# A change to a kernel

A Trainium2 kernel in raw Bass. Each change is traced through the code before it is run; then its result is given, and at the end why.

## The inputs

From the reference program:

~~~python
D_MODEL = 1024
BATCH = 1
SEQ = 256
DEPTH = 2
GRID_W = 64
CTX_LEN = 256
EPS = 1e-6
F32 = jnp.float32
MLA_HEADS = 4
MLA_Q_RANK = 256
MLA_KV_RANK = 128
MLA_NOPE = 64
MLA_ROPE = 32
MLA_V = 64
MLA_QK = MLA_NOPE + MLA_ROPE
Q_BLOCK = 128
ROPE_BASE = 10000.0
HG_HEADS = 4
HG_DK = 64
HG_DV = 64
ML_HEADS = 4
ML_DK = 64
ML_DV = 64
RT_HEADS = 4
RT_DK = 64
RT_DV = 64
CHUNK = 64
N_BRANCH = 4
BRANCH_W = 256
D_FF = 4 * D_MODEL
IN_SIZES = (
    MLA_Q_RANK, MLA_KV_RANK, MLA_ROPE,
    HG_HEADS * HG_DK, HG_HEADS * HG_DV, HG_HEADS * HG_DK, HG_HEADS * HG_DK, HG_HEADS * HG_DV,
    ML_HEADS * ML_DK, ML_HEADS * ML_DK, ML_HEADS * ML_DV, ML_HEADS * ML_DV, 4 * ML_HEADS,
    RT_HEADS * RT_DK, RT_HEADS * RT_DK, RT_HEADS * RT_DV, RT_HEADS * RT_DV,
    N_BRANCH * D_MODEL,
)
IN_WIDTH = sum(IN_SIZES)
kernel_name = 'hybrid_mla_hgrn2_mlstm_retention_dit'
~~~

The reference program's inputs, by name, type and shape:

~~~text
x: float32 [1, 256, 1024]
c: float32 [1, 1024]
ctx: float32 [1, 256, 1024]
c_ctx: float32 [1024]
w_mod: float32 [2, 1024, 6144]
b_mod: float32 [2, 6144]
norm1_g: float32 [2, 1024]
norm2_g: float32 [2, 1024]
w_in: float32 [2, 1024, 7856]
mla_qa_g: float32 [2, 256]
mla_kva_g: float32 [2, 128]
w_uq: float32 [2, 256, 384]
w_ukv: float32 [2, 128, 512]
mla_qn_g: float32 [2, 96]
mla_kn_g: float32 [2, 96]
hg_lb_raw: float32 [2, 256]
hg_norm_g: float32 [2, 64]
ml_gate_b: float32 [2, 16]
ml_norm_g: float32 [2, 64]
rt_decay_logit: float32 [2, 2, 4]
rt_norm_g: float32 [2, 64]
w_branch: float32 [2, 4, 256, 1024]
w_out: float32 [2, 1024, 1024]
w_ff1: float32 [2, 1024, 4096]
w_ff2: float32 [2, 4096, 1024]
~~~

## The kernel

This version passes the check below. Parts that the changes do not touch are left out, as marked.

~~~python
from contextlib import ExitStack
import concourse.bass as bass
from concourse import mybir
ALU = mybir.AluOpType
ACT = mybir.ActivationFunctionType
F32 = mybir.dt.float32
F32R = mybir.dt.float32r
BF16 = mybir.dt.bfloat16
U16 = mybir.dt.uint16
AX_X = mybir.AxisListType.X
P = 128
D = 1024
KD = D // P
LAT = 256
T = 512
# ... lines 16 to 23 left out
MERGES = [(l, n, m) for l in range(DEPTH) for n in (2 - 1, 2, 3, 0) for m in range(KD)]
SLOTS = 3
SLOT = KD * 256 + 2 * 256
# ... lines 27 to 33 left out
MLA, HG, ML, RT = range(4)
# ... lines 35 to 43 left out
    def up(self, event):
        self.count += 1
        self.events[event] = self.count
        return self.sem, 1
    def at(self, event):
        return self.sem, self.reached.get(event, 1)
def extra(l, stage, i):
# ... lines 51 to 54 left out
    if stage == "in":
        return [("mod", 0, 12 + IN_EXTRA.index(i))] if i in IN_EXTRA else []
    n, j = i
    return [("mod", 0, 16 + j)] if n == MLA else []
# ... lines 59 to 74 left out
HG_FILL = [(2, 3), (4, 5), (6,), (7,)]
ML_FILL = (5, 6, 7)
def rt_fill(l, n):
    return (n,) if l == 0 else (2 * n, 2 * n + 1)
PARTED = [("in", n) for n in ("hff", "hfb", "hv", "hg", "mq", "mk", "mv", "mo", "rq", "rk", "rv", "rg")]
# ... lines 80 to 85 stand in the diff
def part_product(l, part):
    kind, j = part[0], part[-1]
    if kind == "in":
        return j, l, 3 if j in VALUES else 1
    return ("wo", l, 2 * j + 1) if kind == "out" else ("gt", l, part[1], 2 * j + 1)
def before_part(l, part):
    n = PARTED.index(part) - 2
    if n >= 0:
        return part_product(l, PARTED[n])
    return part_product(l - 1, PARTED[n]) if l else None
def next_part(part):
    return PARTED[PARTED.index(part) + 1]
# ... lines 98 to 103 left out
def gate_blocks(l, n, js=range(4)):
    return [key for j in js for key in [("gate", l, n, j)] + extra(l, "gate", (n, j))]
def weight_plan():
    plan = []
    for l in range(DEPTH):
        for n in ("hff", "hfb", "hq", "hv", "hg", "mq", "mk", "mv", "mo", "rq", "rk", "rv", "rg"):
            plan += [("in", l, n)] + extra(l, "in", n)
        plan += gate_blocks(l, HG)
        plan += [("in", l, "kv"), ("in", l, "ql")] + gate_blocks(l, ML, [0]) + [("up", l)]
        plan += gate_blocks(l, ML, [1, 2, 3])
        for n in (RT, MLA):
# ... lines 115 to 137 left out
def build(nc, io, reached):
    with ExitStack() as ctx:
        def sb(name, cols, dt=F32):
            return ctx.enter_context(nc.sbuf_tensor(name, [P, cols], dt))
# ... lines 142 to 168 left out
        with ExitStack() as shared:
            H, OUT, ACC, arena, X, ring, crow = [shared.enter_context(nc.sbuf_tensor(name, [P, units * T], F32))
                                  for name, units in (("H", KD), ("OUT", 4), ("ACC", KD), ("arena", 45), ("X", KD),
                                                      ("ring", SLOTS * SLOT // T), ("crow", 4))]
        parts = ctx.enter_context(nc.sbuf_tensor("parts", [P, (3 * KD + 4 + 45 + SLOTS * SLOT // T + 4) * T], F32R))
        whi.append(parts[:, 88 * T:92 * T])
        crow = crow[:, :].rearrange("p (s k) -> p s k", s=2)
        X = X[:, :].rearrange("p (k t) -> p k t", k=KD)
        H = H[:, :].rearrange("p (k t) -> p k t", k=KD)
        ACC = ACC[:, :].rearrange("p (k t) -> p k t", k=KD)
        OUT = OUT[:, :].rearrange("p (n j t) -> p n j t", n=2, j=2)
# ... lines 180 to 201 left out
        def part(i, n):
            return parts[:, i * T:(i + n) * T]
        HID_HI, HID_LO = [part(i, 16).rearrange("p (m t) -> p m t", m=16) for i in (20, 36)]
        H_HI, H_LO = [part(i, KD).rearrange("p (k t) -> p k t", k=KD) for i in (52, 12)]
        W_PARTS = [(part(60, 4), part(8, 4)), (part(0, 4), part(4, 4))]
        NR = unit(8, KD).rearrange("p (k t) -> p k t", k=KD)
# ... lines 208 to 212 left out
        def ff_freed(l, f):
            return product.at(ff_product(l, 2)) if f == 2 else s_wlo.at((l, f, 1))
        M_HI, M_LO = [part(i, KD).rearrange("p (k t) -> p k t", k=KD) for i in (0, 65)]
        A_HI, A_LO = [part(i, KD).rearrange("p (k t) -> p k t", k=KD) for i in (44, 52)]
# ... lines 217 to 222 stand in the diff
            a = 73 * T + (place[part_key(l, part)] % SLOTS) * SLOT
            return parts[:, a:a + SLOT]
        LATE = unit(0, 4).rearrange("p (h t) -> p h t", h=HEADS)
        EARLY = unit(4, 4).rearrange("p (h t) -> p h t", h=HEADS)
# ... lines 227 to 231 left out
        HGT = unit(26, 2).rearrange("p (j t) -> p j t", j=2)
# ... lines 233 to 256 left out
        RG = unit(6, 2).rearrange("p (j t) -> p j t", j=2)
# ... lines 258 to 273 left out
        product = signal("product")
# ... lines 275 to 302 left out
        s_og = signal("branch_gated")
# ... lines 304 to 316 left out
        s_mh = signal("mixer_high")
        s_ml = signal("mixer_low")
# ... lines 319 to 334 left out
        def sources(key):
            kind, l = key[0], key[1]
            if kind == "mod" and key[1:] in MIXER_DOTS + DOTS:
                n = (MIXER_DOTS + DOTS).index(key[1:])
# ... lines 339 to 345 left out
            if kind == "gate":
# ... lines 347 to 360 left out
        for n, key in enumerate(plan):
            slot_count[n % SLOTS] += 16 * len(sources(key))
            ready.append(slot_count[n % SLOTS])
        def weights(pe, key, cols=None):
# ... lines 365 to 367 left out
        FW, BW = slice(0, 64), slice(64, P)
# ... lines 369 to 381 left out
        def _(pe):
            turn = [0]
            holder = {}
            def bank(name, fixed=None):
                b = ROTATING + fixed if fixed is not None else turn[0] % ROTATING
                turn[0] += fixed is None
                before = holder.get(b)
                if before is not None and frees:
                    sig, event = frees[before]
                    pe.wait_ge(*signals[sig].at(event))
                holder[b] = name
                new_banks[name] = b
                return PS[b]
            def dense(name, w, cols, rhs, kt, n, m=P):
                ps = bank(name)
                for k in range(kt):
                    last = pe.matmul(ps[0:m, 0:n], w[:, k, cols:cols + m], rhs[:, k, 0:n],
                                     start=(k == 0), stop=(k == kt - 1))
                last.then_inc(*product.up(name))
            def split(l, part):
# ... lines 402 to 405 left out
                return [w[:, 0:KD * c].rearrange("p (k c) -> p k c", k=KD) for w in (high_of(part), low_of(l, part))]
            def parted(key, l, part, j, x_hi, x_lo, n, first=None, m=P):
                w_hi, w_lo = split(l, part)
                ps = bank(key)
                c = slice(j * P, j * P + m)
                for k in range(KD):
                    if j == 0 and k % 4 == 0:
                        pe.wait_ge(*s_ml.at(("w", l, part, k // 4)))
                    if first:
                        pe.wait_ge(*s_ml.at((first, l, k)))
                    pe.matmul(ps[0:m, 0:n], w_hi[:, k, c], x_hi[:, k, 0:n], start=(k == 0), stop=False)
                    pe.matmul(ps[0:m, 0:n], w_hi[:, k, c], x_lo[:, k, 0:n], start=False, stop=False)
                    last = pe.matmul(ps[0:m, 0:n], w_lo[:, k, c], x_hi[:, k, 0:n], start=False, stop=(k == KD - 1))
                last.then_inc(*product.up(key))
            def value_step(l, name, j, k, ps):
                w_hi, w_lo = split(l, ("in", name))
                t = slice(j * P, (j + 1) * P)
                if j == 0 and k % 4 == 0:
                    pe.wait_ge(*s_ml.at(("w", l, ("in", name), k // 4)))
                pe.matmul(ps[:, 0:256], M_HI[:, k, t], w_hi[:, k, :], start=(k == 0), stop=False)
                pe.matmul(ps[:, 0:256], M_HI[:, k, t], w_lo[:, k, :], start=False, stop=False)
                last = pe.matmul(ps[:, 0:256], M_LO[:, k, t], w_hi[:, k, :], start=False, stop=(k == KD - 1))
# ... lines 428 to 441 left out
            def gate_products(l):
                new_last[("in", l, "mo")] = ("mgp", l)
                pe.wait_ge(*s_ml.at(("mg", l)))
# ... lines 445 to 499 left out
            def first_products(l):
# ... lines 501 to 503 left out
                for k in range(KD):
# ... lines 505 to 508 left out
                    for ps, name, j in tiles:
                        w_hi, w_lo = [w[:, k, j * P:(j + 1) * P] for w in split(l, ("in", name))]
                        if k % 4 == 0:
                            pe.wait_ge(*s_ml.at(("w", l, ("in", name), k // 4)))
                        pe.matmul(ps[:, :], w_hi, M_HI[:, k, :], start=(k == 0), stop=False)
                        pe.matmul(ps[:, :], w_lo, M_HI[:, k, :], start=False, stop=False)
# ... lines 515 to 517 left out
                    for ps, name, j in tiles:
                        w_hi = split(l, ("in", name))[0][:, k, j * P:(j + 1) * P]
                        last = pe.matmul(ps[:, :], w_hi, M_LO[:, k, :], start=False, stop=(k == KD - 1))
# ... lines 521 to 523 left out
            def norm_sum(l, w):
# ... lines 525 to 531 left out
                sums = [(s, slice(s * LAT, (s + 1) * LAT), bank(("ss", l, w, s), fixed=None if s else 0))
# ... lines 533 to 547 left out
            def merge(l, n, ms=range(KD)):
                nt = T if l == 0 else LAT
                last_round = 1 if l == 0 else 0
                for m in ms:
                    j, i = divmod(m, 2)
# ... lines 553 to 566 stand in the diff
                for j in range(2):
                    for i in range(2):
                        last = pe.transpose(ps[:, (2 * j + i) * P:(2 * j + i + 1) * P],
                                            RS[:, g, (2 * i + j) * P:(2 * i + j + 1) * P], tab("ident"))
                last.then_inc(*product.up(("ot", n, l, g)))
# ... lines 572 to 643 left out
            def hgrn_values(l):
# ... lines 645 to 648 left out
                for j in range(2):
                    ps = bank(("o", HG, l, j), fixed=j)
# ... lines 651 to 665 left out
                    last.then_inc(*product.up(("o", HG, l, j)))
# ... lines 667 to 673 left out
            def branch_sum(n, l, j):
# ... lines 675 to 677 left out
                for e in range(2):
                    r = slice(64 * e, 64 * e + 64)
                    last = pe.matmul(ps[r, 0:nt], tab("ones")[r, 0:64], SQ[r, j, 0:nt], start=True, stop=True)
                last.then_inc(*product.up(("os", n, l, j)))
            def mlstm_rows(l):
                pe.wait_ge(*s_lv.at(("before", l, 1, 3)))
# ... lines 684 to 696 left out
            def mlstm_scores(l, h):
                near, far = [slice(64 * x, 64 * x + 64) for x in (h % 2, 1 - h % 2)]
# ... lines 699 to 702 left out
                for i in range(2):
                    s = slice(i * P, (i + 1) * P)
# ... lines 705 to 715 left out
            def mlstm(l):
# ... lines 717 to 723 left out
                for h in range(HEADS):
# ... lines 725 to 732 left out
                    merge(l, HG, HG_FILL[h])
# ... lines 734 to 755 left out
            def retention_scores(l, j):
                for b in range(3 if l == 0 else 2):
                    pair = [bank(("rqk", l, 2 * j + e, b)) for e in range(2)]
                    q0 = LAT if b == 2 else 0
                    for i in range(2):
                        s = i if b == 0 else 2 + i
                        for e, ps in enumerate(pair):
                            r = slice(64 * e, 64 * e + 64)
# ... lines 764 to 767 left out
            def retention_values(l, j):
                pe.wait_ge(*s_rv.at(("prob", l, 2 * j + 1, 2 if l == 0 else 1)))
                ps = bank(("o", RT, l, j), fixed=j)
# ... lines 771 to 779 left out
                last.then_inc(*product.up(("o", RT, l, j)))
# ... lines 781 to 793 left out
            def mla_heads(l):
# ... lines 795 to 815 left out
                for h in range(HEADS):
                    dense(("aq", l, h), w, h * QK, AQL, 2, nt, m=QK)
# ... lines 818 to 861 left out
            def mla_output(l, j, g, n):
                pe.wait_ge(*s_aa.at(("pt", l, 2 * j + 1, g, 1)))
                ps = bank(("o", MLA, l, j), fixed=j) if g == 0 else PS[ROTATING + j]
# ... lines 865 to 883 left out
            def ff_multiply(l, f):
# ... lines 885 to 887 left out
                w_hi, w_lo = [w.rearrange("p (k c) -> p k c", k=kt) for w in ff_parts(l, f)]
                x_hi, x_lo = (H_HI, H_LO) if kind == "ff1" else (HID_HI, HID_LO)
                for j in range(width // P):
                    key = ff_product(l, f, j)
                    ps = bank(key)
                    c = slice(j * P, (j + 1) * P)
                    for k in range(kt):
# ... lines 895 to 898 left out
                        pe.matmul(ps[:, 0:nt], w_hi[:, k, c], x_hi[:, k, 0:nt], start=(k == 0), stop=False)
                        pe.matmul(ps[:, 0:nt], w_hi[:, k, c], x_lo[:, k, 0:nt], start=False, stop=False)
                        last = pe.matmul(ps[:, 0:nt], w_lo[:, k, c], x_hi[:, k, 0:nt], start=False, stop=(k == kt - 1))
                    last.then_inc(*product.up(key))
            def ff_first(l):
                nt = T if l == 0 else LAT
                tiles = [(f, j, bank(ff_product(l, f, j))) for f in range(2) for j in range(2)]
                for k in range(KD):
                    pe.wait_ge(*s_h.at(("h", l, 1, k)))
                    for f, j, ps in tiles:
                        w_hi, w_lo = [w.rearrange("p (k c) -> p k c", k=KD)[:, k, j * P:(j + 1) * P] for w in ff_parts(l, f)]
                        if j == 0 and k % 4 == 0:
                            pe.wait_ge(*s_wlo.at((l, f, k // 4)))
                        pe.matmul(ps[:, 0:nt], w_hi, H_HI[:, k, 0:nt], start=(k == 0), stop=False)
                        pe.matmul(ps[:, 0:nt], w_lo, H_HI[:, k, 0:nt], start=False, stop=False)
                    pe.wait_ge(*s_hl.at(("hl", l, k)))
                    for f, j, ps in tiles:
                        w_hi = ff_parts(l, f)[0].rearrange("p (k c) -> p k c", k=KD)[:, k, j * P:(j + 1) * P]
                        last = pe.matmul(ps[:, 0:nt], w_hi, H_LO[:, k, 0:nt], start=False, stop=(k == KD - 1))
# ... lines 918 to 920 left out
            for l in range(DEPTH):
# ... lines 922 to 946 left out
                for j in range(2):
                    proj(l, "rg", j)
                    if j == 0:
                        for i in range(2):
                            branch_sum(HG, l, i)
                merge(l, HG, [0, 1])
# ... lines 953 to 965 left out
                for j in range(2):
                    branch_sum(RT, l, j)
                for n, (h, g) in enumerate(work):
# ... lines 969 to 971 left out
                    merge(l, RT, rt_fill(l, n))
# ... lines 973 to 976 left out
                merge(l, MLA)
# ... lines 978 to 990 left out
        def _(sp):
            def load(n):
                key = plan[n]
                if n >= SLOTS and blocks_last:
                    last = blocks_last[plan[n - SLOTS]]
                    before = plan[n - SLOTS]
                    user = s_wlo if before[0] in ("ff1", "ff2") and last[0] in range(DEPTH) else product
                    if before[0] == "mod" and before[1:] in MIXER_DOTS + DOTS:
# ... lines 999 to 1020 left out
            def load_home(b):
                n = MIXER_DOTS.index((0, b)) * 2048
# ... lines 1023 to 1027 left out
            for n in range(3, len(plan)):
                load(n)
                if plan[n][0] == "gate" and plan[n][2:] == (HG, 1):
                    l = plan[n][1]
                    sp.wait_ge(*product.at(("o", HG, l, 1)))
# ... lines 1033 to 1039 left out
                if plan[n] == ("in", 1, "hq"):
                    for i, ks in enumerate((slice(0, 6), slice(6, KD))):
                        sp.wait_ge(*s_x.at(("x", 0, 1, ks.stop - 1)))
                        sp.dma_start(io["spill"][:, ks], X[:, ks, 0:LAT]).then_inc(s_spill[i].sem, 16)
                if plan[n][0] == "gate" and plan[n][2:] == (RT, 2):
                    l = plan[n][1]
                    sp.wait_ge(*s_og.at(("og", RT, l, 1)))
# ... lines 1047 to 1050 left out
                if plan[n][0] == "up":
                    sp.wait_ge(*s_og.at(("og", HG, plan[n][1], 1)))
                    sp.dma_start(unit(27)[0:QK], io["tables_mla"]).then_inc(s_atab.sem, 16)
            for ks in (slice(0, 4), slice(4, 7), slice(7, KD)):
# ... lines 1055 to 1058 left out
        def _(act):
            def square(l, w, k):
# ... lines 1061 to 1063 left out
                if l > 0 or w > 0:
                    x = (l if w else l - 1, 0 if w else 1, k)
                    if k == KD - 1:
                        for s in range(n // LAT):
                            a = slice(s * LAT, (s + 1) * LAT)
# ... lines 1069 to 1075 left out
            def norm(l, w):
# ... lines 1077 to 1092 left out
                for s in range(1 if l == 0 and w == 0 else n // LAT):
                    ps = read(act, ("ss", l, w, s))
                    freed(("ss", l, w, s), "squares", ("ln", l, w, s))
                    a = slice(0, n) if l == 0 and w == 0 else slice(s * LAT, (s + 1) * LAT)
# ... lines 1097 to 1104 left out
                high, raw = (H_HI, NR) if w else (M_HI, ACC)
                for k in range(KD):
                    for s in range(n // LAT):
# ... lines 1108 to 1111 left out
                        a = slice(s * LAT, (s + 1) * LAT)
                        last = act.activation(high[:, k, a], raw[:, k, a], ACT.Identity, bias=shift[:, k, s:s + 1])
# ... lines 1114 to 1118 left out
            def first_rows(i):
# ... lines 1120 to 1123 left out
                act.activation(SQ[:, 0, 256 * (i % 2):256 * (i % 2) + 256], ps[:, 0:256], ACT.Copy)\
# ... lines 1125 to 1132 left out
            def modulation_rows(pack):
                act.wait_ge(*product.at(pack_end(pack)))
                if PACKS.index(pack):
                    act.wait_ge(*product.at(("mcol", PACKS[PACKS.index(pack) - 1])))
                freed(("mrow", pack), "modulation_rows", ("row", pack))
                act.activation(mrow, PS[ROTATING + 1][:, 0:256], ACT.Copy).then_inc(*s_row.up(("row", pack)))
            def part_high(l, part):
                before = before_part(l, part) if part in PARTED else None
                if before:
                    act.wait_ge(*product.at(before))
                if (l, part) == (1, PARTED[1]):
                    act.wait_ge(*s_dot.at(("mod",) + DOTS[-1]))
                raw = weights(act, part_key(l, part))
                hi = high_of(part)
                a, b = IN_COLS[part[1]] if part[0] == "in" else (0, 256)
                h = KD * (b - a) // 2
# ... lines 1149 to 1154 stand in the diff
                    for d, (rows, t) in enumerate(((FW, BW), (BW, FW))):
                        ps = read(act, ("hl", l, 64, d, j))
                        freed(("hl", l, 64, d, j), "hgrn_cross", ("x64", l, d, j))
                        o = PT[l][rows].rearrange("p h c t -> p (h c) t")[:, 8 * j:8 * j + 8, t]
                        act.activation(o, ps[rows, :].rearrange("p (x t) -> p x t", x=8), ACT.Copy)\
                            .then_inc(*s_hx.up(("x64", l, d, j)))
            def gate_high(l):
                raw = weights(act, ("in", l, "mo"))[:, 2048:2048 + KD * 16].rearrange("p (k c) -> p k c", k=KD)
                act.activation(MG_W[:, :, 0:16], raw, ACT.Copy).then_inc(*s_mh.up(("mg", l)))
            def gate_rows(l):
                ps = read(act, ("mgp", l))
                freed(("mgp", l), "projected_scalar", ("mgc", l))
                act.activation(SG[0:32, 0, :], ps[0:32, :], ACT.Copy).then_inc(*s_pa.up(("mgc", l)))
            def merged_high(l, ks):
                nt = T if l == 0 else LAT
                for k in ks:
                    act.wait_ge(*s_ma.at(("acc", l, MLA, k)))
                    act.activation(A_HI[:, k, 0:nt], ACC[:, k, 0:nt], ACT.Copy, scale=0.5).then_inc(*s_mh.up(("a", l, k)))
            def split_high(l, f):
# ... lines 1174 to 1177 left out
                raw = weights(act, ff_block(l, f))
                for x in range(2):
                    a = slice(1024 * x, 1024 * (x + 1))
                    act.activation(ff_parts(l, f)[0][:, a], raw[:, a], ACT.Copy).then_inc(*s_whi.up((l, f, x)))
# ... lines 1182 to 1193 left out
            def evac(l, name, j):
# ... lines 1195 to 1211 left out
                elif name == "mq":
                    ps = read(act, key)
                    last = act.activation(LQ[:, j, 0:nt], ps[:, 0:nt], ACT.Copy)
                elif name == "mk":
                    ps = read(act, key)
                    last = act.activation(LK[:, j, :], ps[:, :], ACT.Copy, scale=HD ** -0.5)
# ... lines 1218 to 1227 left out
            def hgrn_cross(l):
                n = T if l == 0 else LAT
                for j in range(2):
                    for d in range(2):
# ... lines 1232 to 1235 left out
                        act.activation(o, i, ACT.Copy).then_inc(*s_hx.up(("x128", l, j, d)))
                part_high(l, ("in", "rq"))
                for h in range(HEADS):
                    ps = read(act, ("h256", l, h))
                    freed(("h256", l, h), "hgrn_cross", ("x256", l, h))
                    act.activation(XP2[:, h, :], ps[:, :], ACT.Copy).then_inc(*s_hx.up(("x256", l, h)))
            def branch_features(n, l):
# ... lines 1243 to 1247 left out
                if n == HG:
                    part_high(l, ("gate", HG, 0))
# ... lines 1250 to 1270 left out
            def merge(l, n, ms=range(KD)):
                nt = T if l == 0 else LAT
                for m in ms:
                    if m % 2 == 0:
                        part_high(l, next_part(("gate", n, m // 2)))
                    ps = read(act, ("gt", l, n, m))
                    freed(("gt", l, n, m), "merge_gate", ("sg", l, n, m))
                    i = MERGES.index((l, n, m))
                    if i >= 3:
                        before = MERGES[i - 3]
                        act.wait_ge(*(s_mv.at(("mp", *before)) if before[1] == HG else s_ma.at(("acc", *before))))
                    act.activation(SG[:, i % 3, 0:nt], ps[:, 0:nt], ACT.Tanh, scale=0.5).then_inc(*s_sg.up(("sg", l, n, m)))
                    if n == MLA and m >= 2:
# ... lines 1284 to 1298 left out
            def swap_halves(l):
                act.wait_ge(*s_pa.at(("mk", l, 1)))
                for o, i in ((LQ2, LQ[:, :, 0:LAT]), (LK2, LK[:, :, LAT:T])):
                    for x in range(2):
                        a, b = slice(64 * x, 64 * x + 64), slice(64 - 64 * x, P - 64 * x)
                        last = act.activation(o[a], i[b], ACT.Copy)
                last.then_inc(*s_la.up(("swapped", l)))
            def mlstm(l):
# ... lines 1307 to 1312 left out
                for h in range(HEADS):
# ... lines 1314 to 1317 left out
                    merge(l, HG, HG_FILL[h])
# ... lines 1319 to 1331 left out
            def mla_keys(l):
                act.wait_ge(*s_og.at(("og", HG, l, 1)))
                ps = read(act, ("kv", l, 0))
                act.activation(AKV, ps[:, :], ACT.Copy).then_inc(*s_aa.up(("kvc", l)))
                freed(("kv", l, 0), "mla_scalar", ("kvsq", l))
                act.activation(SQ[:, 0, :], ps[:, :], ACT.Square).then_inc(*s_aa.up(("kvsq", l)))
            def mla_latents(l):
                nt = T if l == 0 else LAT
                last_round = 1 if l == 0 else 0
                for j in range(2):
                    ps = read(act, ("ql", l, j))
                    act.activation(AQL[:, j, 0:nt], ps[:, 0:nt], ACT.Copy).then_inc(*s_aa.up(("qlc", l, j)))
# ... lines 1344 to 1347 left out
                act.wait_ge(*s_og.at(("og", ML, l, last_round)))
                ps = read(act, ("kv", l, 1))
                freed(("kv", l, 1), "mla_scalar", ("rope", l, 3))
                for h in range(HEADS):
                    act.activation(AK[64:96, h, :], ps[0:32, :], ACT.Copy).then_inc(*s_aa.up(("rope", l, h)))
# ... lines 1353 to 1406 left out
            def mla_turned(l, h, g, n):
                s0 = 0 if g == 0 else 2
                for i in range(2):
# ... lines 1410 to 1414 left out
                    act.activation(APT[n % 4][:, s0:4, i * P:(i + 1) * P],
                                   ps[:, :].rearrange("p (s t) -> p s t", s=4)[:, s0:4, :], ACT.Copy)\
# ... lines 1417 to 1423 left out
            for l in range(DEPTH):
# ... lines 1425 to 1451 left out
                for name, j in FILL[128]:
                    evac(l, name, j)
                part_high(l, ("in", "rk"))
                gate_rows(l)
                mlstm_gates(l)
# ... lines 1457 to 1462 stand in the diff
                merge(l, HG, [0, 1])
                mlstm(l)
                part_high(l, ("in", "ql"))
                branch_tokens(l)
                mla_keys(l)
                part_high(l, ("gate", ML, 0))
                mla_latents(l)
                mla_head_norms(l)
                merge(l, ML, ML_FILL)
# ... lines 1472 to 1477 stand in the diff
                    mla_turned(l, h, g, n)
                    merge(l, RT, rt_fill(l, n))
                for j in range(2):
# ... lines 1481 to 1486 stand in the diff
                merged_high(l, [KD - 2, KD - 1])
                norm(l, 1)
                split_high(l, 2)
                for f in range(FF_STEPS):
# ... lines 1491 to 1503 left out
        def _(dve):
            def norm(l, w):
# ... lines 1506 to 1514 left out
                raw = NR if w else ACC
                for k in range(KD):
                    if l == 0 and w == 0 and k and k % 2 == 0:
                        first_modulation(k // 2)
                    for s in range(n // LAT):
                        a = slice(s * LAT, (s + 1) * LAT)
# ... lines 1521 to 1524 left out
                        last = dve.scalar_tensor_tensor(out=raw[:, k, a], in0=X[:, k, a], scalar=coefv[:, l, w, k, s:s + 1],
# ... lines 1526 to 1533 left out
            def input_low(l, w, k):
                n = T if (w == 0 or l == 0) else LAT
                raw, high, low = (NR, H_HI, H_LO) if w else (ACC, M_HI, M_LO)
# ... lines 1537 to 1539 left out
                for s in range(n // LAT):
                    a = slice(s * LAT, (s + 1) * LAT)
                    last = dve.scalar_tensor_tensor(out=low[:, k, a], in0=raw[:, k, a],
                                                    scalar=modv[:, l, 24 * w + k, s:s + 1], in1=high[:, k, a],
                                                    op0=ALU.add, op1=ALU.subtract)
# ... lines 1545 to 1552 left out
            def part_low(l, part):
                i = place[part_key(l, part)]
                raw = ring[:, (i % SLOTS) * SLOT:(i % SLOTS + 1) * SLOT]
                hi, lo = high_of(part), low_of(l, part)
                a, b = IN_COLS[part[1]] if part[0] == "in" else (0, 256)
                h = KD * (b - a) // 2
                for x in range(2):
# ... lines 1560 to 1565 stand in the diff
                dve.wait_ge(*s_mh.at(("mg", l)))
                dve.tensor_tensor(MG_W[:, :, 16:32], raw, MG_W[:, :, 0:16], ALU.subtract).then_inc(*s_ml.up(("mg", l)))
            def merged_low(l, ks):
                nt = T if l == 0 else LAT
                for k in ks:
                    dve.wait_ge(*s_mh.at(("a", l, k)))
                    dve.scalar_tensor_tensor(out=A_LO[:, k, 0:nt], in0=ACC[:, k, 0:nt], scalar=0.5, in1=A_HI[:, k, 0:nt],
                                             op0=ALU.mult, op1=ALU.subtract)\
                        .then_inc(*s_ml.up(("a", l, k)))
            def split_low(l, f):
                i = place[ff_block(l, f)]
                raw = ring[:, (i % SLOTS) * SLOT:(i % SLOTS + 1) * SLOT]
                hi, lo = ff_parts(l, f)
                for x in range(2):
                    a = slice(1024 * x, 1024 * (x + 1))
                    dve.wait_ge(*s_whi.at((l, f, x)))
                    dve.tensor_tensor(lo[:, a], raw[:, a], hi[:, a], ALU.subtract).then_inc(*s_wlo.up((l, f, x)))
                new_last[ff_block(l, f)] = ff_product(l, f) if f == 2 else (l, f, 1)
            def hidden(l, m):
# ... lines 1585 to 1587 left out
                dve.tensor_tensor(HID_LO[:, m % 16, 0:nt], SG[:, m % 3, 0:nt], HID_HI[:, m % 16, 0:nt], ALU.subtract)\
                    .then_inc(*s_f2.up(("hid", l, m)))
            def first_modulation(i):
# ... lines 1591 to 1597 left out
                k = slice(2 * i, 2 * i + 2)
# ... lines 1599 to 1627 left out
            def dot(key):
# ... lines 1629 to 1633 left out
                for j in range(2):
                    for s in range(sides):
                        if s + 1 < sides and (l, b, j) != DOTS[0] + (0,):
                            dve.wait_ge(*s_dot.at(("scratch", l, b, 0) if j else
                                                  ("scratch",) + DOTS[DOTS.index((l, b)) - 1] + (1,)))
# ... lines 1639 to 1648 left out
            def dot_sums(l, b, n):
                sides = dot_sides(l, b)
                dve.wait_ge(*s_dot.at(("mod", l, b + n - 1)))
                m = slice(2 * b, 2 * b + 2 * n)
# ... lines 1653 to 1663 left out
            def modulation(pack):
# ... lines 1665 to 1667 left out
                m = slice(2 * b, 2 * b + 2 * n)
# ... lines 1669 to 1713 left out
            def hgrn_place(l, L):
# ... lines 1715 to 1724 left out
                i = LEVELS.index(L)
# ... lines 1726 to 1758 left out
            def gate_product(l, L):
                f = F_AT[L].rearrange("p h (b two) -> p h b two", two=2)
                if L > 1:
                    dve.wait_ge(*s_hd.at(("gate", l, L)))
                    dve.wait_ge(*s_hd.at(("ctxearly" if l else "early", l, L)))
                dve.tensor_tensor(F_AT[2 * L], f[:, :, :, 0], f[:, :, :, 1], ALU.mult).then_inc(*s_hd.up(("gate", l, 2 * L)))
            def decay(l, L):
                dve.wait_ge(*product.at(("h128", l, 1, 1) if L == 128 else ("hl", l, L, 1, 1 - l)))
                if L > 1:
                    dve.wait_ge(*s_hd.at(("gate", l, L)))
                for tile, side in ((LATE, "late"), (EARLY, "early")):
                    dve.wait_ge(*s_hd.at((side, l, L)))
                    rows = slice(0, P) if l == 0 or L < 128 else FW if tile is LATE else BW
# ... lines 1772 to 1778 left out
            def branch_features(n, l):
                nt = T if l == 0 else LAT
                gain = prm(l, {HG: "hgn", RT: "rtn"}[n])
                gate, name = {HG: (HGT, "hg"), RT: (RG, "rg")}[n]
# ... lines 1783 to 1787 left out
                        .then_inc(*s_ov.up(("on", n, l, j)))
                if n == HG:
                    part_low(l, ("gate", n, 0))
                for j in range(2):
                    dve.wait_ge(*s_ov.at(("on", n, l, j)))
# ... lines 1793 to 1798 stand in the diff
                    dve.wait_ge(*s_oa.at(("osq", ML, l, g)))
                    dve.tensor_reduce(bsum[:, g, :], SQ[:, g, :].rearrange("p (x f) -> p x f", f=HD), AX_X, ALU.add)\
                        .then_inc(*s_ov.up(("sum", ML, l, g)))
                for g in rounds:
                    dve.wait_ge(*s_oa.at(("ort", ML, l, g)))
# ... lines 1804 to 1811 left out
                part_low(l, ("gate", ML, 0))
                for g in rounds:
                    a = slice(g * LAT, (g + 1) * LAT)
                    dve.wait_ge(*s_pa.at(("mo", l, 1)))
                    ps = read(dve, ("ot", ML, l, g))
                    freed(("ot", ML, l, g), "branch_gated", ("og", ML, l, g))
                    for j in range(2):
                        last = dve.scalar_tensor_tensor(out=OUT[:, ML % 2, j, a], in0=ps[:, j * 256:(j + 1) * 256],
                                                        scalar=prm(l, "mln"), in1=LO[:, j, a], op0=ALU.mult, op1=ALU.mult)
                    last.then_inc(*s_og.up(("og", ML, l, g)))
            def merge(l, n, ms=range(KD)):
                nt = T if l == 0 else LAT
                for m in ms:
                    if m % 2 == 0:
                        part_low(l, next_part(("gate", n, m // 2)))
                    dve.wait_ge(*s_sg.at(("sg", l, n, m)))
                    ps = read(dve, ("br", l, n, m))
                    freed(("br", l, n, m), "merge_product", ("mp", l, n, m))
                    g = SG[:, MERGES.index((l, n, m)) % 3, 0:nt]
                    dve.scalar_tensor_tensor(out=ACC[:, m, 0:nt] if n == HG else g, in0=g, scalar=1.0, in1=ps[:, 0:nt],
                                             op0=ALU.add, op1=ALU.mult)\
                        .then_inc(*s_mv.up(("mp", l, n, m)))
                    if n == MLA and m >= 2:
                        merged_low(l, [m - 2])
            def mlstm_gates(l):
# ... lines 1837 to 1843 left out
                dve.scalar_tensor_tensor(out=logf.rearrange("p s d h -> p (s d h)"),
                                         in0=logf.rearrange("p s d h -> p (s d h)"), scalar=0.0,
                                         in1=gtmp2.rearrange("p s d h -> p (s d h)"), op0=ALU.min, op1=ALU.subtract)\
                    .then_inc(*s_lv.up(("logf", l)))
                for d, seq in ((0, (2, 3, 0, 1)), (1, (3, 2, 1, 0))):
                    dve.wait_ge(*s_lv.at(("logf", l)))
                    last = dve.tensor_copy(lbefore[:, seq[1], d, :], logf[:, seq[0], d, :])
                    for i in (1, 2):
                        last.then_inc(*s_lv.up(("before", l, d, i)))
                        dve.wait_ge(*s_lv.at(("before", l, d, i)))
                        last = dve.tensor_tensor(lbefore[:, seq[i + 1], d, :], lbefore[:, seq[i], d, :],
                                                 logf[:, seq[i], d, :], ALU.add)
                    last.then_inc(*s_lv.up(("before", l, d, 3)))
            def mlstm_columns(l):
# ... lines 1858 to 1864 left out
                dve.tensor_tensor(gp, g[:, :, :, 0, :], f, ALU.subtract).then_inc(*s_lv.up(("cols", l, 0)))
            def mlstm_rows(l):
                rows = slice(0, 64)
                dve.wait_ge(*s_ov.at(("on", HG, l, 1)))
# ... lines 1869 to 1885 left out
            def mlstm(l):
                nt = T if l == 0 else LAT
                nb = 6 if l == 0 else 4
                for h in range(HEADS):
                    for d in range(2):
# ... lines 1891 to 1894 left out
                        for b in range(nb):
                            s, q0 = (b, 0) if b < 4 else (b - 2, LAT)
                            last = dve.tensor_scalar(LE[d][:, b, :], ps[:, q0:q0 + LAT],
                                                     GP[:, s, 32 * d + h:32 * d + h + 1], 0.0, ALU.subtract, ALU.max)
# ... lines 1899 to 1909 left out
                    merge(l, HG, HG_FILL[h])
# ... lines 1911 to 1935 left out
            def retention_decays():
                for l in range(DEPTH):
                    dve.wait_ge(*s_la.at(("rln", l)))
                    dve.scalar_tensor_tensor(out=sm[:, 8 * l:8 * l + 8], in0=sm[:, 8 * l:8 * l + 8], scalar=0.0,
                                             in1=sm[:, 32 + 8 * l:40 + 8 * l], op0=ALU.min, op1=ALU.subtract)\
# ... lines 1941 to 2040 left out
            def residual(l, product_key, event):
# ... lines 2042 to 2046 left out
                for s in range(nt // LAT):
                    a = slice(s * LAT, (s + 1) * LAT)
# ... lines 2049 to 2062 left out
            dve.tensor_tensor(lbt[:, 0:4], prm(1, "lb"), prm(0, "lb"), ALU.subtract).then_inc(*s_mod.up("lbdiff"))
# ... lines 2064 to 2069 left out
            for l in range(DEPTH):
# ... lines 2071 to 2125 left out
                branch_features(HG, l)
                mlstm_rows(l)
                merge(l, HG, [0])
                if l == 0:
                    mixer_dot(15)
                merge(l, HG, [1])
# ... lines 2132 to 2140 left out
                branch_features(RT, l)
                for n, (h, g) in enumerate(work):
# ... lines 2143 to 2146 left out
                        dve.reciprocal(asum[:, 0:g + 1], asum[:, 0:g + 1]).then_inc(*s_av.up(("asum", l)))
                    merge(l, RT, rt_fill(l, n))
                for j in range(2):
                    dve.wait_ge(*product.at(("ao", l, j, nt // LAT - 1)))
                    dve.wait_ge(*s_oa.at(("rb", l, j)))
# ... lines 2152 to 2157 stand in the diff
                    if m in (0, 2, 4):
                        part_low(l, ("out", 1 + m // 2))
                    if m == 0:
                        dve.wait_ge(s_xr.sem, 16 * (l + 1))
                    if m == KD - 1:
# ... lines 2163 to 2196 left out
        def _(pool):
            def merge(l, n, ms=range(KD)):
                nt = T if l == 0 else LAT
                for m in ms:
                    pool.wait_ge(*s_mv.at(("mp", l, n, m)))
                    before = MERGES[MERGES.index((l, n, m)) - KD]
                    if before[1] != HG:
                        pool.wait_ge(*s_ma.at(("acc", *before)))
                    pool.tensor_tensor(ACC[:, m, 0:nt], ACC[:, m, 0:nt], SG[:, MERGES.index((l, n, m)) % 3, 0:nt], ALU.add)\
# ... lines 2206 to 2244 left out
            for l in range(DEPTH):
# ... lines 2246 to 2253 left out
                merge(l, RT)
                merge(l, MLA)
                for m in range(32):
                    hidden(l, m)
        new = {name: s.events for name, s in signals.items()}
# ... lines 2259 to 2308 left out
def kernel(x, c, ctx, c_ctx, w_mod, b_mod, norm1_g, norm2_g, w_in, mla_qa_g, mla_kva_g, w_uq, w_ukv,
# ... lines 2310 to 2370 left out
    def program(reached):
        nc = bacc.Bacc("TRN2", target_bir_lowering=False, num_devices=1, dynamic_dma_scratch_size=1024)
        io = {n: nc.dram_tensor(f"in_{n}", a.shape, mb.dt.from_np(a.dtype), kind="ExternalInput").ap()
              for n, a in arrays.items()}
# ... lines 2375 to 2381 left out
    r = run_bass_kernel_spmd(nc, [{f"in_{n}": a for n, a in arrays.items()}], core_ids=[0])
    out = r.results[0]["out_0"]
    return np.ascontiguousarray(out.transpose(2, 1, 0).reshape(1, LAT, D))
~~~

## The check

Each version is built for the chip and then run in the instruction-level simulator with its race detector on. The run must end, and the outputs must be finite and agree with the reference within bounds. A version can fail by a data race, a semaphore race, a deadlock, NaN or inf, wrong values, a read of memory that it has not written, or a refusal by the build. The simulator fills memory that was never written with NaN and refuses most reads of bytes that still belong to an earlier tile. The race detector takes semaphore waits and drains, with what follows from them, as order. Queue order serves between TensorE's matmuls and transposes, except in the row-tile case below; on another engine it does not order a compute instruction's write after an earlier compute instruction's read, whatever the distance. It also counts as data races, when nothing orders them, two engines on one PSUM bank and 32-partition quadrant, reads included; two matmuls from different row tiles of one tiling mode into one bank and quadrant; and two Pool instructions in which different Q7 cores both read or both write the same 16 partitions, the cores being counted from each operand's start partition. A wait on an engine's compute instruction covers its earlier compute instructions. Most reads of SBUF or PSUM bytes last written under another tensor's name are refused, padding included.

## Change 1, to the kernel above

~~~diff
--- before.py
+++ after.py
@@ -80,6 +80,8 @@
 PARTED += [("gate", HG, j) for j in range(4)] + [("in", "kv"), ("in", "ql")]
 PARTED += [("gate", n, j) for n in (ML, RT, MLA) for j in range(4)] + [("out", b) for b in range(4)]
 VALUES = ("hv", "mv", "rv")
+OUT_HIGH = {HG: 12, RT: 8, MLA: 17}
+BRANCH_HIGH = {HG: 14, RT: 10, MLA: 10}
 FF_STEPS = 4 * KD
 def part_key(l, part):
     return (part[0], l) + part[1:]
@@ -217,6 +219,16 @@
         HQ_HI = part(52, 4)
         MG_W = part(64, 1)[:, 128:384].rearrange("p (k c) -> p k c", k=KD)
         XR = unit(0, KD).rearrange("p (k t) -> p k t", k=KD)
+        def branch_high(n, j):
+            return part(BRANCH_HIGH[n] + j % 2, 1).rearrange("p (k c) -> p k c", k=2)
+        def branch_low(l, n, j):
+            return low_of(l, ("gate", n, j))[:, 2048:2560].rearrange("p (k c) -> p k c", k=2)
+        def branch_before(n, j):
+            i = PARTED.index(("gate", n, j)) - 2
+            before = PARTED[i]
+            return before[1:] if before[0] == "gate" and before[1] in OUT_HIGH else None
+        OUT_HI = {n: part(i, 2).rearrange("p (j t) -> p j t", j=2) for n, i in OUT_HIGH.items()}
+        OUT_LO = {n: part(8 + 2 * (n % 2), 2).rearrange("p (j t) -> p j t", j=2) for n in OUT_HIGH}
         def high_of(part):
             return HQ_HI if part == ("in", "hq") else whi[PARTED.index(part) % 2]
         def low_of(l, part):
@@ -553,14 +565,32 @@
                     slot = weights(pe, ("gate", l, n, j))
                     wb = slot[:, 2048:2560].rearrange("p (k c) -> p k c", k=2)
                     parted(("gt", l, n, m), l, ("gate", n, j), i, M_HI, M_LO, nt)
-                    if m == 0:
-                        pe.wait_ge(*s_og.at(("og", n, l, last_round if n == ML else 1)))
-                    dense(("br", l, n, m), wb, i * P, OUT[:, n % 2], 2, nt)
+                    if n in OUT_HIGH:
+                        branch_parted(l, n, j, i, nt)
+                    else:
+                        if m == 0:
+                            pe.wait_ge(*s_og.at(("og", n, l, last_round)))
+                        dense(("br", l, n, m), wb, i * P, OUT[:, n % 2], 2, nt)
                     if i:
                         new_last[("gate", l, n, j)] = ("br", l, n, m)
                     else:
                         for key in extra(l, "gate", (n, j)):
                             modulation(key)
+            def branch_parted(l, n, j, i, nt):
+                w_hi, w_lo = branch_high(n, j), branch_low(l, n, j)
+                x_hi, x_lo = OUT_HI[n], OUT_LO[n]
+                key = ("br", l, n, 2 * j + i)
+                ps = bank(key)
+                c = slice(i * P, (i + 1) * P)
+                if i == 0:
+                    pe.wait_ge(*s_ml.at(("branch", l, n, j)))
+                for k in range(2):
+                    if i + j == 0:
+                        pe.wait_ge(*s_ml.at(("out", l, n, k)))
+                    pe.matmul(ps[:, 0:nt], w_hi[:, k, c], x_hi[:, k, 0:nt], start=(k == 0), stop=False)
+                    pe.matmul(ps[:, 0:nt], w_hi[:, k, c], x_lo[:, k, 0:nt], start=False, stop=False)
+                    last = pe.matmul(ps[:, 0:nt], w_lo[:, k, c], x_hi[:, k, 0:nt], start=False, stop=(k == 1))
+                last.then_inc(*product.up(key))
             def branch_turn(n, l, g):
                 pe.wait_ge(*s_ov.at(("on", n, l, g)))
                 ps = bank(("ot", n, l, g))
@@ -1149,6 +1179,17 @@
                 for x in range(2):
                     act.activation(hi[:, h * x:h * (x + 1)], raw[:, h * x:h * (x + 1)], ACT.Copy)\
                         .then_inc(*s_mh.up(("w", l, part, x)))
+                if part[0] == "gate" and part[1] in OUT_HIGH:
+                    n, j = part[1:]
+                    if branch_before(n, j):
+                        act.wait_ge(*product.at(("br", l, branch_before(n, j)[0], 2 * branch_before(n, j)[1] + 1)))
+                    act.activation(branch_high(n, j), raw[:, 2048:2560].rearrange("p (k c) -> p k c", k=2), ACT.Copy)\
+                        .then_inc(*s_mh.up(("branch", l, n, j)))
+            def out_high(n, l):
+                nt = T if l == 0 else LAT
+                for j in range(2):
+                    act.wait_ge(*s_og.at(("og", n, l, j)))
+                    act.activation(OUT_HI[n][:, j, 0:nt], OUT[:, n % 2, j, 0:nt], ACT.Copy).then_inc(*s_mh.up(("out", l, n, j)))
             def hgrn_halves(l):
                 act.wait_ge(*s_hp.at(("pt", l, 32, 1, 1 - l)))
                 for j in range(2 if l == 0 else 1):
@@ -1457,6 +1498,7 @@
                 part_high(l, ("in", "rv"))
                 part_high(l, ("in", "rg"))
                 branch_features(HG, l)
+                out_high(HG, l)
                 for j in range(2):
                     evac(l, "rg", j)
                 swap_halves(l)
@@ -1472,6 +1514,7 @@
                 branch_features(RT, l)
                 work = work_of(l)
                 mla_exp(l, *work[0], 0)
+                out_high(RT, l)
                 for n, (h, g) in enumerate(work):
                     if n + 1 < len(work):
                         mla_exp(l, *work[n + 1], n + 1)
@@ -1481,6 +1524,7 @@
                     ps = read(act, ("rb", l, j))
                     freed(("rb", l, j), "branch_raw", ("rb", l, j))
                     act.activation(RS[:, j, 0:nt], ps[:, 0:nt], ACT.Copy).then_inc(*s_oa.up(("rb", l, j)))
+                out_high(MLA, l)
                 merge(l, MLA)
                 if l == 0:
                     modulation_rows(PACKS[0])
@@ -1560,6 +1604,17 @@
                     c = slice(h * x, h * (x + 1))
                     dve.wait_ge(*s_mh.at(("w", l, part, x)))
                     dve.tensor_tensor(lo[:, c], raw[:, c], hi[:, c], ALU.subtract).then_inc(*s_ml.up(("w", l, part, x)))
+                if part[0] == "gate" and part[1] in OUT_HIGH:
+                    n, j = part[1:]
+                    dve.wait_ge(*s_mh.at(("branch", l, n, j)))
+                    dve.tensor_tensor(branch_low(l, n, j), raw[:, 2048:2560].rearrange("p (k c) -> p k c", k=2),
+                                      branch_high(n, j), ALU.subtract).then_inc(*s_ml.up(("branch", l, n, j)))
+            def out_low(n, l):
+                nt = T if l == 0 else LAT
+                for j in range(2):
+                    dve.wait_ge(*s_mh.at(("out", l, n, j)))
+                    dve.tensor_tensor(OUT_LO[n][:, j, 0:nt], OUT[:, n % 2, j, 0:nt], OUT_HI[n][:, j, 0:nt], ALU.subtract)\
+                        .then_inc(*s_ml.up(("out", l, n, j)))
             def gate_low(l):
                 a = (place[("in", l, "mo")] % SLOTS) * SLOT + 2048
                 raw = ring[:, a:a + KD * 16].rearrange("p (k c) -> p k c", k=KD)
@@ -1793,6 +1848,7 @@
                     dve.wait_ge(*s_pa.at((name, l, 1)))
                     dve.tensor_tensor(OUT[:, n % 2, j, 0:nt], RS[:, j, 0:nt], gate[:, j, 0:nt], ALU.mult)\
                         .then_inc(*s_og.up(("og", n, l, j)))
+                out_low(n, l)
             def branch_tokens(l):
                 rounds = range(2 if l == 0 else 1)
                 for g in rounds:
@@ -2152,6 +2208,7 @@
                     freed(("o", MLA, l, j), "branch_gated", ("og", MLA, l, j))
                     dve.tensor_tensor(OUT[:, MLA % 2, j, 0:nt], PS[ROTATING + j][:, 0:nt], RS[:, j, 0:nt], ALU.mult)\
                         .then_inc(*s_og.up(("og", MLA, l, j)))
+                out_low(MLA, l)
                 merge(l, MLA)
                 merged_low(l, [KD - 2, KD - 1])
                 for m in range(KD):
~~~

### Trace

1. Hunks in order.
- Constants: `OUT_HIGH` {HG 12, RT 8, MLA 17}, `BRANCH_HIGH` {HG 14, RT 10, MLA 10}.
- Views: `branch_high` is one unit of `parts`; `branch_low` is the ring slot's columns 2048:2560; `OUT_HI` is two units of `parts`; `OUT_LO` is units 8+2*(n%2).
- PE `merge`: HG, RT and MLA branch products become `branch_parted`, six matmuls per m, with waits on `s_ml`.
- ACT `part_high`: an extra copy into `branch_high`. New `out_high` follows HG features, precedes the RT merges, and precedes the MLA merge.
- DVE `part_low`: an extra subtract into `branch_low`. New `out_low` writes `OUT_LO`, called after features of HG and RT and before MLA's merge.

2. Address map. The shared tensors are taken in order H 8, OUT 4, ACC 8, arena 45, X 8, ring 3*2560/512 = 15, crow 4, totalling 92 units. That equals the `parts` width, 24+4+45+15+4 = 92. The `shared` block ends before `parts` is allocated, so the two overlay. Thus H is 0-7, OUT 8-11, ACC 12-19, arena 20-64, X 65-72, ring 73-87, crow 88-91. Existing views confirm this: the ring view starts at `73 * T`, and `whi` takes `88 * T:92 * T`, which is crow. `part(i, n)` is `parts[:, i * T:(i + n) * T]`, an absolute unit with no arena offset.

3. New views on that map, with `MLA, HG, ML, RT = range(4)`.
- `OUT_LO`: HG and RT at 10-11, MLA at 8-9. These are the same bytes as `OUT[:, n % 2]`, so the low half is written in place.
- `OUT_HI`: HG at 12-13 = ACC[0], ACC[1]; RT at 8-9 = OUT[:, 0]; MLA at 17-18 = ACC[5], ACC[6].
- `branch_high`: HG at 14 and 15 = ACC[2], ACC[3]; RT and MLA at 10 and 11 = OUT[:, 1].
The question is whether ACC is idle while HG's products run.

4. Waits into the first HG product. ACT's `out_high(HG, 0)` waits `og` j, writes units 12 and 13, and ups ("out", 0, HG, j). DVE's `out_low` waits that and ups `s_ml`. PE at i+j == 0 waits ("out", 0, HG, 0) and ("out", 0, HG, 1), so m=0 has both halves. The weight half goes ACT copy, `s_mh` branch, DVE subtract, `s_ml` branch, PE wait at i == 0. This chain is complete, and the in-place subtract reads raw after ACT has read it, by the `s_mh` wait.

5. Earlier contents of ACC. ACC held the raw norm, read by `input_low` and by ACT's high copy. `input_low` reads ACC alongside `M_HI` to make `M_LO`, and the projections use `M_LO`. ACT's `part_high` then waits for a product of such a projection through `before_part`, so the first writes into 12-15 come after those reads.

6. DVE merge, HG, m=0. The line is `out=ACC[:, m, 0:nt] if n == HG else g`. At m=0 it writes ACC[0], unit 12, columns 0:512 at l=0. It waits `s_sg` ("sg", 0, HG, 0) and ("br", 0, HG, 0), so PE's m=0 reads of unit 12 are finished. What remains is PE's later reads.

7. PE merge, HG, m=1 (j=0, i=1). `parted` issues 24 matmuls for ("gt", 0, HG, 1); its weight wait is only at `j == 0` of its own argument, which is i here, so none is taken. `branch_parted` with i=1 takes neither the branch wait nor the out wait. It then reads `x_hi[:, 0, 0:512]`, unit 12, in the first matmul. Could a bank wait cover mp of m=0? `bank` waits for the free of the previous holder of a rotating bank. The value of `ROTATING` is left out; m=0 takes gt then br, and m=1 takes the next two turns, so reusing br 0's bank would need ROTATING of 2 or 3 (or fewer). `first_products` keeps several tiles at once, and MLA and HG score code holds further banks, though the number itself is unseen. Bank 0..ROTATING-1 plus the fixed j=0 and j=1 make up eight, which points to about 6; then m=1 does not reuse br 0's bank.

8. Thus PE's m=1 read of unit 12 and DVE's m=0 write of ACC[0] have no semaphore between them. Different engines have no order except through semaphores, as the Trainium skill's overview page says of the independent instruction streams. DVE does its `part_low` of gate 1 first, then the m=0 product; PE spends 24 matmuls on the gate. Either may come first, and both are unordered accesses to the same SBUF bytes.

9. Suppose some order held through an unseen bank wait. Then the data would still be gone: unit 12 would contain the m=0 merged value under the name ACC, read through `parts`. Such a read of bytes last written under another name is refused. With m=2 the same applies: DVE at m=1 writes ACC[1], unit 13, and PE reads `x_hi[:, 1]` at m=2..7. At m=2 and m=3 DVE writes ACC[2] and ACC[3], where ACT places `branch_high` for j=2 and j=3. ACT's wait there is on br 1 or br 3, not on mp.

10. Last HG trip, m=7: PE reads units 12 and 13 after eight merge writes were due, so the high half of OUT could not survive on any schedule.

11. RT. ACT's HG merge pattern repeats for ML: at m=6 it calls `part_high` of `next_part(("gate", ML, 3))`, gate RT 0, writing unit 10. Later RT features write OUT[:, 1], units 10-11, and `out_low(RT)` writes them again, so gate RT 0's high weights are destroyed. A second fault.

12. MLA. `out_high(MLA)` writes ACC[5] and ACC[6] while they hold the running sum that Pool reads with `ACC[:, m, 0:nt]`. A third fault, met later. Operand legality holds: ACT and DVE write SBUF, and PE takes float32r operands from SBUF.

13. Weighing. The HG overlap at l=0 is met first. Its first form is the unordered pair of DVE's ACC[0] write at m=0 and PE's `OUT_HI` read at m=1, expected as a data race. The rival is the refusal of the same read as bytes written under ACC, if DVE lands first and that check speaks before the detector. The forecast is a data race, with that refusal second.

Verdict before the run: it fails with a data race (chance of passing: 3 in 100).

### Result

The version failed with a data race.

~~~text
RaceCondition: Single-core race (core 0)
READ(parts) without proper synchronization with prior op WRITE(ACC) which is DVE instruction #218, but this READ is only synchronized with DVE instructions through #214.
Prior Instruction I-12881 : DVE TensorScalarPtr wait:S[product]>=117 out=[dt.float32@ACC_set:[[4096, 128], [1, 512]]] in=[dt.float32@SG_set:[[1536, 128], [1, 512]], 1, dt.float32@ps2_set:[[512, 128], [1, 512]]] op0=AluOpType.add reverse0=False op1=AluOpType.mult reverse1=False apply_transpose=False is_tensor_scalar_addr=False is_scalar_tensor_tensor=True is_tensor_tensor_scan=False negate_second_output=False  update:S[merge_product]++1
Current Instruction I-1723 :  PE Matmult wait:S[branch_raw]>=3 out=[dt.float32@ps4_set:[[512, 128], [1, 512]]] in=[dt.float32r@parts_set+6144:[[47104, 128], [1, 512]], dt.float32r@parts_set+7296:[[47104, 128], [1, 128]]] start_tensor_calc=True stop_tensor_calc=False tile_size=(128, 128) tile_position=(0, 0) 
~~~

## Trying a fix

Step 8 found it: DVE #218 writes ACC[0] while PE reads `parts_set+6144`, unit 12, with weights at +7296, unit 14. `part` counts absolutely; 12, 8, 17, 14, 10 fit only as arena units. All five need the arena's base, 20, which also cures steps 11 and 12.

~~~diff
--- before.py
+++ after.py
@@ -81,6 +81,6 @@
 PARTED += [("gate", n, j) for n in (ML, RT, MLA) for j in range(4)] + [("out", b) for b in range(4)]
 VALUES = ("hv", "mv", "rv")
-OUT_HIGH = {HG: 12, RT: 8, MLA: 17}
-BRANCH_HIGH = {HG: 14, RT: 10, MLA: 10}
+OUT_HIGH = {HG: 32, RT: 28, MLA: 37}
+BRANCH_HIGH = {HG: 34, RT: 30, MLA: 30}
 FF_STEPS = 4 * KD
 def part_key(l, part):
~~~

The high halves move to units 28 to 35, 37 and 38, off ACC and OUT. `XR` at 20 to 27, `A_HI` and `A_LO` from 44 up, and `RG` at 26 and 27 stay clear; `NR` takes 28 to 35 only in the later norm. No space is added. The risk is an arena view or a missing wait in left-out lines, above all scratch of the mLSTM or MLA work, so a second race remains possible; a pass is somewhat likelier. Chance of passing: 66 in 100.

The patched version failed with a data race.

~~~text
RaceCondition: Single-core race (core 0)
WRITE(parts) without proper synchronization with prior op WRITE(arena) that updates retention_tables_loaded to 16, but this WRITE only waited on retention_tables_loaded >= 0. The prior op is SDMA packets on HWDGE queue of SP (qSPDynamicHW) engines 0,1,2,3,4,5,6,7,8,9,10,11,12,13,14,15 (#41 on engine 0).
Prior Instruction I-10098 :  SP DMACopy wait:S[hgrn_decayed]>=25 out=[dt.float32@arena_set+4096:[[23040, 128], [1, 2560]]] in=[dt.float32@in_tables_rt_set:[[2560, 128], [1, 2560]]] queue=qSPDynamicHW mode=Copy oob_is_err=True cce_op=AluOpType.bypass single_packet=False ant_dge_precooked=True  update:S[retention_tables_loaded]+=16
[cut]
~~~

### A second try, on top of the first

The new addresses take the ACC overlap away, and a second fault that it hid is now reported. The message is cut, so the current instruction is unnamed. The prior SP DMA writes `arena_set+4096`, 2560 columns: arena units 8 to 12, absolute 28 to 32. `OUT_HIGH[HG]` at 32 shares the last, and `out_high(HG, l)` writes it with no wait for the retention tables; that is likely the reported write. A wait would still let it destroy them. The first patch fell short there. HG's high half needs two units free until ("br", l, HG, 7). `OUT[:, 0]`, absolute 8 and 9, is: `OUT_LO[HG]` has 10 and 11, and DVE writes ML's output only after its own HG merges, whose m=7 waits for that product. RT and MLA come after the retention, so their places stay.

~~~diff
--- before.py
+++ after.py
@@ -81,5 +81,5 @@
 PARTED += [("gate", n, j) for n in (ML, RT, MLA) for j in range(4)] + [("out", b) for b in range(4)]
 VALUES = ("hv", "mv", "rv")
-OUT_HIGH = {HG: 32, RT: 28, MLA: 37}
+OUT_HIGH = {HG: 8, RT: 28, MLA: 37}
 BRANCH_HIGH = {HG: 34, RT: 30, MLA: 30}
 FF_STEPS = 4 * KD
~~~

HG's high half leaves the tables' units. In the second layer units 8 and 9 held the feed-forward low weights and MLA's output; ACT's wait for `og` covers DVE's writes there, and the products seen cover PE's reads. Three risks remain: first-layer use of `OUT[:, 0]` in left-out lines, gate RT 0's high weights at unit 30 landing before the retention has read its tables, and unseen scratch at 34 to 38. A pass is near even. Chance of passing: 48 in 100.

The patched version passed the check.

The pass confirms that `OUT[:, 0]` is free during HG's merges and that RT's and MLA's places hold as ordered (not run on a chip). It cures the fault: the high halves get bytes that nothing else writes while they are in use, with no wait added and nothing of the change given up. "fit only as arena units" and "All five need the arena's base" are false: HG's pair now works at absolute 8. "a second fault that it hid" is false as well: the first patch made the clash with the tables, by moving HG's pair to 32. That this clash was HG's was a guess from a cut message; the pass bears it out, since only HG's pair moved. That 34 to 38 were free, and that 28 to 31 were free in time for RT and MLA, rested on left-out lines.

## Why change 1 failed

Engines are ordered only by semaphores, by the Trainium skill's overview; `branch_parted` takes its `s_ml` waits only at `i == 0` or `i + j == 0`, so m=1 takes neither. Before the change the same merge wrote ACC while PE read OUT; with it `OUT_HI[HG]`, at absolute 12 and 13, lies over ACC[0] and ACC[1], which that merge writes while PE still needs the high half. The fault that the first patch made has its own rule: a write over bytes that a DMA filled needs that DMA's completion, and the bytes must also be dead, since a wait alone would still lose the tables.

A chip would be harmed by the first: DVE finishes its m=0 to 3 products before `part_low` of gate 3, which PE needs at m=6, so units 12 and 13 are overwritten by then (not run).

The trace in hindsight. The forecast was right. Steps 7 and 8 decided it. Step 7 is false in "ROTATING of 2 or 3 (or fewer)": br 1 comes two turns after br 0, so only 1 or 2 would reuse its bank; with 3 it takes gt 0's. Its estimate of about 6 was a guess on left-out lines; ps2 and ps4 settle that the banks differ. Step 10 is false in "after eight merge writes were due": the m=7 product waits for br 7, so at most seven precede that read. The faults of steps 11 and 12 were not reached by the first run; the patched version moves RT's and MLA's high weights to 30 and 31 and MLA's `OUT_HI` to 37 and 38, so it has neither overlap. The trace did not foresee the clash with the retention tables, which exists only once the units are read as the arena's.

To carry over. When a change places new views by number over overlaid memory, convert each number to the absolute unit and list who writes it, DMA loads included, between the first write and the last read, not just before the first, and who still has to read what the bytes held before.
